# A change to a kernel

A Trainium2 kernel in Tile. Each change is traced through the code before it is run; then its result is given, and at the end why.

## The inputs

From the reference program:

~~~python
D_MODEL = 1024
BATCH = 1
SEQ = 256
DEPTH = 2
GRID_W = 64
CTX_LEN = 256
NORM_EPS = 1e-6
N_MOD = 6
D_RNN = 1024
LRU_HEADS = 16
LRU_BW = D_RNN // LRU_HEADS
LRU_C = 8.0
CONV_W = 4
CONV_LEFT = 2
RET_HEADS = 8
RET_DK = 64
RET_DV = 128
RET_CHUNK = 128
ATT_HEADS = 16
ATT_KV_HEADS = 4
ATT_HD = 64
ATT_WIN = 128
ATT_BLOCK = 128
ROPE_BASE = 10000.0
N_GROUPS = 4
EXPERTS_PER_GROUP = 8
N_EXPERTS = N_GROUPS * EXPERTS_PER_GROUP
TOP_K = 2
D_EXPERT = 512
MOE_BLOCK = 128
N_BRANCHES = 3
IN_SPLITS = (D_RNN, D_RNN, RET_HEADS * RET_DK, RET_HEADS * RET_DK, RET_HEADS * RET_DV,
             RET_HEADS * RET_DV, ATT_HEADS * ATT_HD, ATT_KV_HEADS * ATT_HD, ATT_KV_HEADS * ATT_HD,
             N_BRANCHES * D_MODEL)
D_IN = sum(IN_SPLITS)
CTX_STATE_PARTS = (0, 3, 4, 7, 8)
kernel_name = 'hybrid_lru_retention_swa_hmoe_dit'
~~~

The reference program's inputs, by name, type and shape:

~~~text
x: float32 [1, 256, 1024]
c: float32 [1, 1024]
ctx: float32 [1, 256, 1024]
c_ctx: float32 [1024]
w_mod: float32 [2, 1024, 6144]
b_mod: float32 [2, 6144]
norm1_g: float32 [2, 1024]
norm2_g: float32 [2, 1024]
w_in: float32 [2, 1024, 9728]
lru_conv_w: float32 [2, 4, 1024]
lru_conv_b: float32 [2, 1024]
lru_wa: float32 [2, 2, 16, 64, 64]
lru_ba: float32 [2, 2, 1024]
lru_wx: float32 [2, 2, 16, 64, 64]
lru_bx: float32 [2, 2, 1024]
lru_lambda: float32 [2, 2, 1024]
ret_lambda: float32 [2, 2, 8]
attn_sink: float32 [2, 16]
w_branch_a: float32 [2, 1024, 1024]
w_branch_b: float32 [2, 1024, 1024]
w_branch_c: float32 [2, 1024, 1024]
w_out: float32 [2, 1024, 1024]
router_group_w: float32 [2, 1024, 4]
router_group_b: float32 [2, 4]
router_expert_w: float32 [2, 1024, 32]
router_expert_b: float32 [2, 32]
expert_w_gate: float32 [2, 32, 1024, 512]
expert_w_up: float32 [2, 32, 1024, 512]
expert_w_down: float32 [2, 32, 512, 1024]
final_norm_g: float32 [1024]
~~~

## The kernel

This version passes the check below. Parts that the changes do not touch are left out, as marked.

~~~python
import collections
import math
from contextlib import ExitStack
import numpy as np
import concourse.bass as bass
import concourse.tile as tile
from concourse import mybir
from concourse._compat import with_exitstack
F32 = mybir.dt.float32
F32R = mybir.dt.float32r
I32 = mybir.dt.int32
AF = mybir.ActivationFunctionType
ALU = mybir.AluOpType
AX = mybir.AxisListType
P = 128
D = 1024
KT = D // P
SEG = 256
DEPTH = 2
EPS = 1e-6
D_IN = 9728
C_AX, C_AY, C_BQ, C_BK, C_BV, C_BG, C_CQ, C_CK, C_CV, C_GATE = (
    0, 1024, 2048, 2560, 3072, 4096, 5120, 6144, 6400, 6656)
NE = 32
DE = 512
CAP = 64
NEG = -1e30
RET_ORDER = [[[], [], [], [], ["k0", "q0", "v0", "g0", "v1", "g1", "k1", "q1", "v2", "g2", "v3", "g3"]],
             [["k0"], ["v0"], ["v1"], ["v2"], ["k1", "q0", "g0", "q1", "g1", "g2", "v3", "g3"]]]
RET_ORDER = [[[(s[0], int(s[1])) for s in part] for part in parts] for parts in RET_ORDER]
def _const_table():
    f32 = np.float32
    cols, at = [], {}
    def put(name, a):
        a = np.asarray(a, f32).reshape(P, -1)
        at[name] = (sum(c.shape[1] for c in cols), a.shape[1])
        cols.append(a)
    def inv(dim):
        return (f32(10000.0) ** (-(np.arange(0, dim, 2, dtype=f32) / f32(dim)))).astype(f32)
    pos = np.arange(SEG, dtype=f32)
    p = np.arange(P)
    dd = p % 64
    row, col = np.floor(pos / 64).astype(f32), (pos % 64).astype(f32)
    base = np.where((dd < 32)[:, None], row[None, :], col[None, :]).astype(f32)
    def rot(half):
        r = np.zeros((P, P), f32)
        for m in range(P):
            if m % (2 * half) < half:
                r[m + half, m] = -1.0
            else:
                r[m - half, m] = 1.0
        return r
# ... lines 53 to 70 left out
def body(ctx: ExitStack, tc: tile.TileContext, A, cst, at, out):
    nc = tc.nc
    sb = ctx.enter_context(tc.tile_pool(name="sb", bufs=1))
    psp = ctx.enter_context(tc.tile_pool(name="psp", bufs=8, space=bass.MemoryType.PSUM))
    BUFS = {"uT": 4, "yhl": 4, "y32": 2, "mg": 2, "raw": 2, "ws": 6, "dc": 1, "t4": 7, "t2": 11, "da": 1}
    SIZE = {"uT": 2048, "yhl": 2048, "y32": 2048, "mg": 2048, "raw": 2048, "ws": 1024, "dc": 2048, "t4": 1024,
            "t2": 512, "da": 640}
    cnt = [0]
    def T(tag, shape, dt=F32, name=None):
        cnt[0] += 1
        n = int(np.prod(shape[1:]))
        if tag in BUFS:
            assert n <= SIZE[tag], (tag, shape)
            return sb.tile(list(shape), dt, tag=tag, bufs=BUFS[tag], name=f"{name or tag}_{cnt[0]}",
                           padded_shape=[P, *shape[1:]] if shape[0] != P else None)
        return sb.tile(list(shape), dt, tag=tag, name=f"{name or tag}_{cnt[0]}")
    def S(shape, dt=F32, name="sm", bufs=2):
        cnt[0] += 1
        return sb.tile(list(shape), dt, tag=name, bufs=bufs, name=f"{name}_{cnt[0]}")
    def PS(shape, name="ps"):
        cnt[0] += 1
        return psp.tile(list(shape), F32, tag="ps", bufs=8, name=f"{name}_{cnt[0]}")
    act, dve, pool, pe = nc.scalar, nc.vector, nc.gpsimd, nc.tensor
    NCOL, NDR, NDA = cst.shape[1], at["cosa"][0], at["id"][0]
    cs = sb.tile([P, NCOL - NDA], F32, tag="cst", name="cst")
    nc.sync.dma_start(cs, cst[:, NDA:])
    dcs = {}
    def load_tables():
        dcs["r"] = T("dc", [P, NDR], name="dcr")
        nc.sync.dma_start(dcs["r"], cst[:, :NDR])
        dcs["a"] = T("da", [P, at["am"][0] - NDR], name="dca")
        nc.sync.dma_start(dcs["a"], cst[:, NDR:at["am"][0]])
    def load_mask():
        am = T("t2", [P, 2, P], name="am")
        nc.sync.dma_start(am, cst[:, at["am"][0]:NDA].rearrange("p (t n) -> p t n", t=2))
        dve.tensor_copy(amr, am)
    def C(name):
        o, n = at[name]
        if o >= NDA:
            return cs[:, o - NDA:o - NDA + n]
        return dcs["r"][:, o:o + n] if o < NDR else dcs["a"][:, o - NDR:o - NDR + n]
    amr = sb.tile([P, 2, P], F32R, tag="amr", name="amr")
    ident = C("id")
    identr = sb.tile([P, P], F32R, tag="identr", name="identr")
    dve.tensor_copy(identr, ident)
    ones = sb.tile([P, P], F32, tag="ones", name="ones")
    dve.memset(ones, 1.0)
    mhalf = sb.tile([P, 16], F32, tag="mhalf", name="mhalf")
    dve.memset(mhalf, -0.5)
    def rsqrt(dst, src, scale, n):
        pool.tensor_scalar(dst, src, scale, EPS, op0=ALU.mult, op1=ALU.add)
        pool.tensor_tensor(dst, dst, mhalf[:, :n].rearrange("p (a b) -> p a b", b=dst.shape[2])
                           if len(dst.shape) == 3 else mhalf[:, :n], op=ALU.pow)
    hd = tc.dram_tile([SEG, D], F32, name="h_dram")
    def src_rows(L, t):
        if L == 0:
            return A["ctx"][0, t * P:(t + 1) * P] if t < 2 else A["x"][0, (t - 2) * P:(t - 1) * P]
        return hd[(t - 2) * P:(t - 1) * P]
    class Dense:
        def __init__(self, seq):
            self.seq, self.at, self.raws, self.parts = seq, 0, {}, {}
        def load(self, upto):
            for i in range(len(self.raws), min(upto + 1, len(self.seq))):
                w2d, c0 = self.seq[i]
                self.raws[i] = T("raw", [P, 8, 256])
                nc.sync.dma_start(self.raws[i], w2d[:, c0:c0 + 256].rearrange("(k p) n -> p k n", p=P))
        def split(self, upto):
            for i in range(len(self.parts), min(upto + 1, len(self.seq))):
                self.load(i)
                raw, his, los = self.raws[i], [], []
                for kh in range(2):
                    hi = T("ws", [P, 4, 256], F32R, name="whi")
                    lo = T("ws", [P, 4, 256], F32R, name="wlo")
                    act.copy(hi, raw[:, 4 * kh:4 * kh + 4])
                    dve.tensor_sub(lo, raw[:, 4 * kh:4 * kh + 4], hi.bitcast(F32))
                    his.append(hi)
                    los.append(lo)
                self.parts[i] = his, los
        def ahead(self):
            self.load(self.at + 1)
            self.split(self.at)
        def step(self):
            i = self.at
            self.at += 1
            self.split(i)
            self.load(i + 2)
            self.split(i + 1)
            return self.parts[i]
        def T(self, x, n0, n1):
            xhi, xlo = x
            his, los = self.step()
            ps = [PS([P, n1 - n0], "pT") for _ in range(2)]
            for kh in range(2):
                for j in range(2):
                    for k in range(4):
                        kk = 4 * kh + k
                        wh, wl = his[kh][:, k, j * P:(j + 1) * P], los[kh][:, k, j * P:(j + 1) * P]
                        pe.matmul(ps[j], wh, xhi(kk)[:, n0:n1], start=kk == 0, stop=False)
                        pe.matmul(ps[j], wh, xlo(kk)[:, n0:n1], start=False, stop=False)
                        pe.matmul(ps[j], wl, xhi(kk)[:, n0:n1], start=False, stop=kk == 7)
                    tick()
            return ps
        def first(self, x):
# ... lines 174 to 176 left out
            for kh in range(2):
# ... lines 178 to 180 left out
                for c in range(2):
                    hi = T("ws", [P, 4, 256], F32R, name="whi")
                    lo = T("ws", [P, 4, 256], F32R, name="wlo")
                    act.copy(hi, self.raws[c][:, 4 * kh:4 * kh + 4])
                    dve.tensor_sub(lo, self.raws[c][:, 4 * kh:4 * kh + 4], hi.bitcast(F32))
                    parts.append((hi, lo))
                if kh:
                    self.at = 2
# ... lines 189 to 203 left out
        def N(self, x, t0, t1):
# ... lines 205 to 207 left out
            for b in range(t0 // 2, t1 // 2):
                ps = PS([P, 2, 256], "pN")
                for i in range(2):
# ... lines 211 to 217 left out
                    tick()
                res.append(ps)
            return res
    def dense_list(L):
        w, seq = A["w_in"][L], []
        at_ = {"k": C_BK, "q": C_BQ, "v": C_BV, "g": C_BG}
        for c in range(5):
            if c < 4:
                seq += [(w, C_AX + 256 * c), (w, C_AY + 256 * c)]
            seq += [(w, at_[op] + 256 * i) for op, i in RET_ORDER[L][c]]
        def br(x, nm):
            return [s for dc in range(4) for s in ((w, C_GATE + D * x + 256 * dc), (A[nm][L], 256 * dc))]
        def cq(g):
            return [(w, C_CQ + 256 * g)]
# ... lines 232 to 236 left out
    sT = sb.tile([P, 8, 32], F32, tag="sT", name="sT")
# ... lines 238 to 245 left out
    hs = {}
    for t in range(4):
        hs[t] = T("t4", [P, D], name="h0")
        nc.sync.dma_start(hs[t], src_rows(0, t))
    def load_mod0(i, half, kq, tag):
        w = T(tag, [P, 4, 512], name="wmod")
        nc.sync.dma_start(w, A["w_mod"][0, :, i * D + 512 * half:i * D + 512 * half + 512]
                          .rearrange("(p k) n -> p k n", k=8)[:, 4 * kq:4 * kq + 4])
        return w
    def load_mod(L, i, kq, tag):
        w = T(tag, [P, 2, D], name="wmod")
        nc.sync.dma_start(w, A["w_mod"][L, :, i * D:(i + 1) * D]
                          .rearrange("(p k) n -> p k n", k=8)[:, 2 * kq:2 * kq + 2])
        return w
    def load_bias(L, i):
        bt = T("t2", [P, SEG], name="bmod")
        pool.memset(bt, 0.0)
        for m in range(2):
            src = A["b_mod"][L, i * D:(i + 1) * D]
            if L == 0 and i < 2:
                nc.sync.dma_start(bt[m::32, :].rearrange("g (h n) -> g h n", h=2),
                                  src.rearrange("(h g n) -> g h n", h=2, g=4))
            else:
                nc.sync.dma_start(bt[m::32, :], src.rearrange("(g n) -> g n", g=4))
        return bt
    wmod, bmod = {}, {}
    rows, lam_all = [T("t2", [96, P], name="rows") for _ in range(DEPTH)], T("t2", [P, 64], name="lam")
    sinkb = sb.tile([P, 32], F32, tag="sinkb", name="sinkb")
    def load_small(n):
        if n == 2:
            for dst, nm in ((lam_all[:, 32:64], "ret_lambda"), (sinkb, "attn_sink")):
                nc.sync.dma_start(dst, bass.AP(tensor=A[nm].tensor, offset=A[nm].offset, ap=[[0, P], [1, 32]]))
            return
        L = 0 if n < 2 else 1
        for o, nr, nm in (((0, 8, "norm1_g"), (8, 32, "lru_conv_w"), (40, 8, "lru_conv_b")) if n == 0 else
                          ((48, 16, "lru_ba"), (64, 16, "lru_bx"), (80, 16, "lru_lambda")) if n == 1 else
                          ((0, 8, "norm1_g"), (8, 32, "lru_conv_w"), (40, 8, "lru_conv_b"), (48, 16, "lru_ba"),
                           (64, 16, "lru_bx"), (80, 16, "lru_lambda"))):
            src = A[nm][L] if len(A[nm].shape) == 2 else A[nm][L].rearrange("j d -> (j d)")
            nc.sync.dma_start(rows[L][o:o + nr, :], src.rearrange("(r c) -> r c", c=P))
# ... lines 286 to 295 left out
    def vectors(L):
        ps = PS([P, 96])
        pe.transpose(ps, rows[L], ident[:96, :96])
        vt = sb.tile([P, 96], F32, tag=f"vec{L}", name=f"vec{L}")
        dve.tensor_copy(vt, ps)
        dve.tensor_scalar(vt[:, 48:80], vt[:, 48:80], 0.5, None, op0=ALU.mult)
        dve.tensor_copy(lam_all[:, 16 * L:16 * L + 16], vt[:, 80:96])
        vec.append(vt)
    sp = sb.tile([P, 64], F32, tag="sp", name="sp")
    spm = sb.tile([P, 2, 32], F32, tag="spm", name="spm")
    nsp = sb.tile([P, 32], F32, tag="nsp", name="nsp")
    def softplus():
        mx, ab, kf, r, e, w = (T("t2", [P, 64], name=f"spx{i}") for i in range(6))
        ki = T("t2", [P, 64], I32, name="spi")
        MAGIC = 12582912.0
# ... lines 311 to 364 left out
    def mod_half(half):
# ... lines 366 to 373 left out
        for i in (1, 0):
# ... lines 375 to 380 left out
            dve.tensor_copy(modT[0][i][:, :, 4 * half:4 * half + 4].rearrange("p m g -> p g m"),
                            pt.rearrange("p (g x) -> p g x", g=4)[:, :, 0:2])
    def bcast(dst, dram_row):
        nc.sync.dma_start(dst, bass.AP(tensor=dram_row.tensor, offset=dram_row.offset, ap=[[0, P], [1, D]]))
    soon, pend, fills, ticks, rate = collections.deque(), collections.deque(), [iter(())], [0], [1.0]
    def tick():
        ticks[0] += 1
        while soon:
            soon.popleft()()
        for _ in range(int(ticks[0] * rate[0]) - int((ticks[0] - 1) * rate[0])):
            if pend:
                pend.popleft()()
        if ticks[0] % 4:
            next(fills[0], None)
    def drain():
        while soon:
            soon.popleft()()
        while pend:
            pend.popleft()()
    def staged(units, step):
        rows = collections.defaultdict(list)
        for u, stages in enumerate(units):
            for off, order, fn in stages:
                rows[u * step + off].append((order, u, fn))
        return [[f for _, _, f in sorted(rows[n], key=lambda r: r[:2])] for n in range(min(rows), max(rows) + 1)]
    def push(rows):
        for fs in rows:
            pend.append(lambda fs=fs: [f() for f in fs])
    def split(dst_hi, dst_lo, src):
        act.copy(dst_hi, src)
        dve.tensor_sub(dst_lo, src, dst_hi.bitcast(F32))
# ... lines 412 to 414 left out
        def rest():
            pr = PS([P, SEG], "prot")
            pe.matmul(pr, C("rot" + kind), x[:, SEG:], start=True, stop=True)
            tmp = T("t2", [P, SEG], name="rtmp")
            dve.tensor_mul(tmp, pr, C("sin" + kind))
            dve.tensor_mul(x[:, SEG:], x[:, SEG:], C("cos" + kind))
            dve.tensor_add(x[:, SEG:], x[:, SEG:], tmp)
            if then:
                then(x)
        soon.append(rest)
        return x
    def rms_scale(x, junk):
        ss = S([P, 1], name="ss", bufs=4)
        act.activation(junk, x, AF.Square, accum_out=ss)
        rs = S([P, 1], name="rs", bufs=4)
        rsqrt(rs, ss, 1.0 / D, 1)
        return rs
    def norm1(L, hs):
        xs = {}
        xt = [T("uT", [P, 2, D], name="xn") for _ in range(2)]
# ... lines 435 to 464 left out
        def modulate(half, n):
            if early:
                mod_half(half)
            s1, ck = modT[L][0], slice(4 * half, 4 * half + n)
            dve.scalar_tensor_tensor(a1[:, :, ck], modT[L][1][:, :, ck], 1.0, vt[:, None, ck].to_broadcast([P, 2, n]),
                                     op0=ALU.add, op1=ALU.mult)
            for k in range(4 * half, 4 * half + n):
                u = us[k] if early else T("t2", [P, 4, P], name="u")
                act.activation(u[:, 0:2], us[k][:, 0:2], AF.Identity, scale=a1[:, 1, k:k + 1], bias=s1[:, 1, k:k + 1])
                dve.tensor_scalar(u[:, 2:4], us[k][:, 2:4], a1[:, 0, k:k + 1], s1[:, 0, k:k + 1],
                                  op0=ALU.mult, op1=ALU.add)
                split(hi[k // 4][:, k % 4], lo[k // 4][:, k % 4], u.rearrange("p t n -> p (t n)"))
# ... lines 477 to 483 left out
    def load_lru_w(L, c):
        wb = lru_w[L, c] = T("t4", [P, 2, 4, P], name="lruw")
        ms = pool.memset(wb, 0.0)
        if L and c == 0:
            tc.keep_in_program_order(ms)
        for di in range(2):
            for ty, nm in enumerate(("lru_wa", "lru_wx")):
                for par in range(2):
                    nc.sync.dma_start(
                        wb[64 * par:64 * par + 64, :, 2 * di + ty, 64 * par:64 * par + 64],
                        A[nm][L, di, 4 * c + par:4 * c + 4:2].rearrange("k i j -> i k j"))
    def lru(L, dn, u, q0, between):
        vt = vec[L]
        y = [T("y32", [P, 4, 512], name="ya") for _ in range(2)]
        for c in range(4):
            lru_block(L, dn, u, q0, vt, y, c)
            between(c)
        return y
# ... lines 502 to 505 left out
        px, py = dn.first(x) if dn.at == 0 and q0 == 0 else (dn.T(x, 0, 512), None)
# ... lines 507 to 537 left out
        py = py or dn.T(x, q0, 512)
# ... lines 539 to 549 left out
        def root():
            act.activation(st["T"], st["T"], AF.Sqrt, scale=-1.0)
# ... lines 552 to 575 left out
    def retention(L, dn, x, q0):
# ... lines 577 to 597 left out
        def score(h, jt):
            d, r = H[h], slice(64 * (h % 2), 64 * (h % 2) + 64)
            if jt == 0:
                d["sA"] = T("t2" if L else "t4", [P, 2, 512 - q0], name="rsA")
            ps = PS([P, 512], "prs")
            pe.matmul(ps[:, q0:], d["k"][r, jt * P:(jt + 1) * P], d["q"][r, q0:], start=True, stop=True)
            o = P - P * jt
            dve.tensor_mul(d["sA"][:, jt].rearrange("p (s n) -> p s n", n=SEG),
                           ps.rearrange("p (s n) -> p s n", s=2)[:, s0:], d["tab"][:, s0:, o:o + SEG])
        def score_lat(h):
            d, r = H[h], slice(64 * (h % 2), 64 * (h % 2) + 64)
            sB = d["sB"] = T("t2", [P, 2, SEG], name="rsB")
            ps = PS([P, 2, SEG], "prs2")
            for jt in range(2):
                pe.matmul(ps[:, jt], d["k"][r, SEG + jt * P:SEG + (jt + 1) * P], d["q"][r, SEG:], start=True, stop=True)
            for jt in range(2):
                o = P - P * jt
                dve.tensor_mul(sB[:, jt], ps[:, jt], d["tab"][:, 0, o:o + SEG])
        def value(h, ts):
            d, hh = H[h], h % 2
            if "py" not in d:
                d["py"] = PS([P, 4, P], "pry")
            for t in ts:
                ops = [(d["sA"][:, jt, (t - t0) * P:(t - t0 + 1) * P], jt) for jt in range(2)]
                if t >= 2:
                    ops += [(d["sB"][:, jt, (t - 2) * P:(t - 1) * P], 2 + jt) for jt in range(2)]
                for n, (sc, kt) in enumerate(ops):
                    pe.matmul(d["py"][:, t], sc, d["v"][:, kt, hh * P:(hh + 1) * P], start=n == 0, stop=n == len(ops) - 1)
# ... lines 626 to 639 left out
        def put(h):
            d, hh = H[h], h % 2
            if "y" not in st:
                st["y"] = [T("y32", [P, 4, 512], name="yb") for _ in range(2)]
            pt = PS([P, 4, P], "pryT")
            for t in range(t0, 4):
                pe.transpose(pt[:, t], d["sg"][:, t - t0, hh * P:(hh + 1) * P], ident)
            act.activation(st["y"][h // 4][:, h % 4, q0:], pt[:, t0:].rearrange("p t n -> p (t n)"), AF.Copy, scale=0.5)
# ... lines 648 to 652 left out
        K, Q, V = {}, {}, {}
        def keys(c):
            pk = dn.T(x, 0, 512)
            kt = T("t4", [P, 2, 512], name="rk2") if L else [T("t2", [P, 512], name="rk") for _ in range(2)]
            for i in range(2):
                K[2 * c + i] = rope_T(pk[i], 0.125, 0, "r", "rk", dst=kt[:, i] if L else kt[i])
        def queries(c):
            pq = dn.T(x, q0, 512)
            for i in range(2):
                Q[2 * c + i] = rope_T(pq[i], 1.0, q0, "r", "rq")
        def values(pr):
            V[pr] = T("t4", [P, 4, 256], name="rv")
            for b, ps in enumerate(dn.N(x, 0, 4)):
                act.copy(V[pr][:, 2 * b:2 * b + 2], ps)
        def gates(pr):
            sg = T("t2", [P, 2, 256], name="rg") if L else T("t4", [P, 4, 256], name="rg")
            for b, ps in enumerate(dn.N(x, t0, 4)):
                o = sg[:, 2 * b:2 * b + 2]
                act.activation(o, ps, AF.Tanh, scale=0.5)
                dve.scalar_tensor_tensor(o, o, 1.0, ps, op0=ALU.add, op1=ALU.mult)
            for hh in range(2):
                H[2 * pr + hh].update(k=K[pr], q=Q[pr], v=V[pr], sg=sg)
            n = 6 if pr else 7
            push(rows[:n] if pr < 3 else rows)
            del rows[:n]
        run = {"k": keys, "q": queries, "v": values, "g": gates}
        def early(c):
            for op, i in RET_ORDER[L][c]:
                run[op](i)
        def late(steps):
            for n, (op, i) in enumerate(RET_ORDER[L][4]):
                run[op](i)
                if n == (5 if L else 1):
                    push(steps)
            return st
        return early, late
    def attention(L, dn, x, q0):
        t0 = q0 // P
        pk = dn.T(x, 0, 512)
        ks, ys, Q = [], {}, [None] * 4
# ... lines 693 to 733 left out
        def scale(d, ts):
            nt, pr, e = len(ts), d["p"], d["e"]
            dve.tensor_add(e[:, :nt], e[:, :nt], d["s"][:, :nt])
            dve.reciprocal(e[:, :nt], e[:, :nt])
            for i in range(nt):
                n = 512 // nt
                dve.tensor_scalar(pr[:, i * n:(i + 1) * n], pr[:, i * n:(i + 1) * n], e[:, i:i + 1], None, op0=ALU.mult)
        def flip(d, on_act):
            pt = PS([P, 4, P], "pat")
            for j in range(4):
                pe.transpose(pt[:, j], d["p"][:, j * P:(j + 1) * P], ident)
            d["pT"] = T("t2", [P, 4, P], name="apT")
            if on_act:
                act.copy(d["pT"], pt)
            else:
                dve.tensor_copy(d["pT"], pt)
        def value(G, pTs, g, hg):
            if hg == 0:
                G["py"] = PS([P, 4, P], "pay")
            nk = len(pTs[0])
            for kt in range(nk):
                for i in range(2):
                    pe.matmul(G["py"][64 * i:64 * i + 64, hg], v[:, kt, g * 64:g * 64 + 64], pTs[i][kt],
                              start=kt == 0, stop=kt == nk - 1, tile_position=(0, 64 * i))
# ... lines 758 to 771 left out
        def unit(d, g, hg, ts, more):
            units.append([(0, 0, lambda: score(d, g, hg, ts)), (1, 3, lambda: scale(d, ts)),
                          (2, 2, lambda n=len(units): flip(d, n % 2 == 0))] + more)
        for g in range(4):
            for s in range(q0 // SEG, 2):
                G = {}
                for hg in range(4):
                    ds = [{} for _ in range(1 if s == 0 else 2)]
                    def val(G=G, ds=ds, g=g, hg=hg, s=s):
                        value(G, [[ds[0]["pT"][:, 2 * i + kt] for kt in range(2)] for i in range(2)] if s == 0
                              else [[d["pT"][:, kt] for kt in range(4)] for d in ds], g, hg)
                    for i, d in enumerate(ds):
                        more = []
                        if i == len(ds) - 1:
                            more = [(3, 1, val)]
                            if hg == 3:
                                more.append((4, 4, lambda a=(G, g, s): put(*a)))
                        unit(d, g, hg, (0, 1) if s == 0 else (2 + i,), more)
        rows = staged(units, 1)
        per = 7 if q0 else 11
        def parts(qr, res):
            q = T("t4", [P, 2, 512], F32R, name="aq2")
            for hh in range(2):
                r, o = slice(64 * hh, 64 * hh + 64), slice(64 - 64 * hh, 128 - 64 * hh)
                act.copy(q[r, hh, q0:], qr[r, q0:])
                dve.tensor_sub(q[o, hh, q0:], qr[r, q0:], q[r, hh, q0:].bitcast(F32))
            res.append(q)
        def query(g):
            pq = dn.T(x, q0, 512)
            Q[g] = []
            for i in range(2):
                rope_T(pq[i], 0.125, q0, "a", "aq", lambda qr: parts(qr, Q[g]))
            push(rows[per * g:per * g + per] if g < 3 else rows[per * g:])
        return ys, query
    def split_y(y, q0, tag="yhl"):
        res = {}
        def part(k):
            if not res.get(k // 4):
                res[k // 4] = [T(tag[k // 4] if isinstance(tag, tuple) else tag, [P, 4, 512], F32R, name="y" + nm)
                               for nm in ("hi", "lo")]
            hi, lo = res[k // 4]
            yy = y() if callable(y) else y
            tc.keep_in_program_order(act.copy(hi[:, k % 4, q0:], yy[k // 4][:, k % 4, q0:]))
            dve.tensor_sub(lo[:, k % 4, q0:], yy[k // 4][:, k % 4, q0:], hi[:, k % 4, q0:].bitcast(F32))
        get = (lambda k: res[k // 4][0][:, k % 4]), (lambda k: res[k // 4][1][:, k % 4])
        return get, [[lambda k=k: part(k), lambda k=k: part(k + 1)] for k in range(0, 8, 2)]
    def gate(dn, u, q0):
        ths = []
        for p in dn.T(u, q0, 512):
            th = T("t2", [P, 512 - q0], name="gth")
            act.activation(th, p, AF.Tanh, scale=0.5)
            ths.append(th)
        return ths
    def product(x, dc, dn, y, ths, q0, mg):
        pb = dn.T(y, q0, 512)
        for j in range(2):
            d = 2 * dc + j
            dst = mg[d // 4][:, d % 4, q0:]
            if x == 0:
                dve.scalar_tensor_tensor(dst, ths[j], 1.0, pb[j], op0=ALU.add, op1=ALU.mult)
            else:
                dve.scalar_tensor_tensor(ths[j], ths[j], 1.0, pb[j], op0=ALU.add, op1=ALU.mult)
                dve.tensor_add(dst, dst, ths[j])
    def by_block(v):
        return v.rearrange("p (k q) -> p q k", k=8)
    def out_proj(L, dn, mm, q0, ex):
        t0 = q0 // P
        m2 = T("mg", [P, 2, D], name="mod2")
        for m in range(2 if L == 0 else 1):
            bcast(m2[:, m], mod_d[L][2][m])
        a2 = T("mg", [P, 2, D], name="a2")
        g2 = T("t4", [P, D], name="g2")
        bcast(g2, A["norm2_g"][L])
        for m in range(2 if L == 0 else 1):
            bcast(a2[:, m], mod_d[L][4][m])
            dve.scalar_tensor_tensor(a2[:, m], a2[:, m], 1.0, g2, op0=ALU.add, op1=ALU.mult)
        hs, vs, ss = {}, {}, S([P, 4, 4], name="vss", bufs=1)
        for t in range(t0, 4):
            hs[t] = T("t4", [P, D], name="h")
            nc.sync.dma_start(hs[t], src_rows(L, t))
        if L == 0:
            v01 = T("uT", [P, 2, D], name="v01")
            vs = {t: v01[:, t] for t in range(2)}
        vs.update((t, T("t4", [P, D], name="v")) for t in (2, 3))
        for nch in range(4):
            ps = dn.N(mm, t0, 4)
            if nch < 2:
                ex.load((7 if nch else 3) if L else (5 if nch else 1))
            for b in range(t0 // 2, 2):
                for i in range(2):
                    t = 2 * b + i
                    tmp = T("t2", [P, 256], name="otmp")
                    cc = slice(256 * nch, 256 * nch + 256)
                    dve.scalar_tensor_tensor(tmp, ps[b - t0 // 2][:, i], 0.5, m2[:, 1 - b, cc], op0=ALU.mult, op1=ALU.mult)
                    dve.tensor_add(hs[t][:, cc], hs[t][:, cc], tmp)
                    q = slice(32 * nch, 32 * nch + 32)
                    dve.tensor_mul(by_block(vs[t])[:, q], hs[t][:, cc].rearrange("p (q k) -> p q k", k=8),
                                   a2[:, 1 - b, cc].rearrange("p (q k) -> p q k", k=8))
                    act.activation(tmp, hs[t][:, cc], AF.Square, accum_out=ss[:, t, nch:nch + 1])
        return hs, vs, ss
    def onehot(R, qd, NTL):
        OH = T("ws", [P, NTL, 4, CAP], F32R, name="OH")
        dve.tensor_tensor(OH, C("io")[:, None, None, :].to_broadcast([P, NTL, 4, CAP]),
                          R[:, :, 4 * qd:4 * qd + 4].unsqueeze(3).to_broadcast([P, NTL, 4, CAP]), op=ALU.is_equal)
        return OH
    def norm2_router(L, vs, ss, q0, ex):
        t0 = q0 // P
        NTL = 4 - t0
        s2, s2n = T("raw", [P, 2, D], name="s2"), T("raw", [P, 2, D], name="s2n")
        for m in range(2 if L == 0 else 1):
            bcast(s2n[:, m], mod_d[L][3][m])
            pool.tensor_copy(by_block(s2[:, m]), s2n[:, m].rearrange("p (q k) -> p q k", k=8))
        da = T("da", [P, 288 + NTL * NE], name="rt")
        wr = da[:, :288].rearrange("p (k n) -> p k n", k=8)
        R = da[:, 288:288 + NTL * NE].rearrange("p (t n) -> p t n", t=NTL)
        W2 = S([P, NTL, NE, 2], F32R, name="W2", bufs=1)
        nc.sync.dma_start(wr[:, :, 0:4], A["router_group_w"][L].rearrange("(p k) n -> p k n", p=P))
        nc.sync.dma_start(wr[:, :, 4:36], A["router_expert_w"][L].rearrange("(p k) n -> p k n", p=P))
        br = S([P, 36], name="br", bufs=1)
        for o, n, nm in ((0, 4, "router_group_b"), (4, 32, "router_expert_b")):
            s = A[nm][L]
            nc.sync.dma_start(br[:, o:o + n], bass.AP(tensor=s.tensor, offset=s.offset, ap=[[0, P], [1, n]]))
        ex.load(10 if L else 8)
        vh = [T("uT", [P, 2, D], F32R, name="vhi") for _ in range(NTL // 2)]
        vl = [T("uT", [P, 2, D], F32R, name="vlo") for _ in range(NTL // 2)]
        lg = T("t2", [P, NTL, 36], name="lg")
        def part(tl, eng):
            hi, lo, v = vh[tl // 2][:, tl % 2], vl[tl // 2][:, tl % 2], vs[t0 + tl]
            tc.keep_in_program_order(act.copy(hi, v))
            tc.keep_in_program_order(eng.tensor_sub(lo, v, hi.bitcast(F32)))
# ... lines 902 to 909 left out
        for b in range(NTL // 2):
            vT = {}
            for tl in (2 * b, 2 * b + 1):
                for kh in range(2):
# ... lines 914 to 917 left out
                    vT[tl, kh] = T("t2", [P, 4, P], name="vT")
                    (dve.tensor_copy if kh and t0 + tl > 1 else act.copy)(vT[tl, kh], ps)
            for tl in (2 * b, 2 * b + 1):
                for k in range(8):
# ... lines 922 to 926 left out
        def t3(n, name, tag=None):
            return T("t2", [P, NTL, n], name=name) if tag else S([P, NTL, n], name=name, bufs=1)
        def first_max(val, n, name):
            mx = t3(1, name + "m")
            dve.tensor_reduce(mx, val, axis=AX.X, op=ALU.max)
            eq = t3(n, name + "e")
            dve.tensor_tensor(eq, val, mx.to_broadcast([P, NTL, n]), op=ALU.is_equal)
            cand = t3(n, name + "c")
            io = C("io")[:, None, :n].to_broadcast([P, NTL, n])
            dve.scalar_tensor_tensor(cand, eq, -1000.0, io, op0=ALU.mult, op1=ALU.add)
            mn = t3(1, name + "n")
            dve.tensor_reduce(mn, cand, axis=AX.X, op=ALU.min)
            dve.tensor_tensor(eq, cand, mn.to_broadcast([P, NTL, n]), op=ALU.is_equal)
            return eq, mx
# ... lines 941 to 956 left out
        M = T("t2", [P, NTL + 1, NE], name="M")
# ... lines 958 to 966 left out
        OH = onehot(R, 0, NTL)
        RT = T("t2", [NE, NTL, P], F32R, name="RT")
# ... lines 969 to 989 left out
        W = t3(NE, "Wf", 1)
# ... lines 991 to 997 left out
        dve.tensor_scalar(nb, ct, float(CAP), None, op0=ALU.is_gt)
# ... lines 999 to 1007 left out
        dve.tensor_scalar(ov, R, float(CAP), None, op0=ALU.is_gt)
        V = t3(NE, "V", 1)
        dve.tensor_add(V, R, bs[:, None, :].to_broadcast([P, NTL, NE]))
        dve.tensor_mul(V, V, ov)
        V12 = S([P, NTL, 2], name="V12", bufs=1)
        for i, Mx in enumerate((M1, M2)):
            dve.tensor_mul(Wt, V, Mx)
            dve.tensor_reduce(V12[:, :, i:i + 1], Wt, axis=AX.X, op=ALU.add)
        w12 = S([P, NTL, 2], name="w12", bufs=1)
        dve.tensor_copy(w12[:, :, 0:1], w1)
        dve.tensor_copy(w12[:, :, 1:2], w2)
        ni = S([1, 1], I32, name="ni", bufs=1)
        dve.tensor_copy(ni, en[0:1, NE - 1:NE])
        return dict(OH=OH, vh=vh, vl=vl, R=R, RT=RT, W2=W2, V12=V12, w12=w12, en=en, ni=ni, NTL=NTL, t0=t0)
    class Experts:
        def __init__(self, L, slots):
            self.L, self.slots, self.tiles = L, slots, []
            self.again = [t for t in slots if t[-1] != "*"]
            order = []
            for p in range(NE // 2):
                order += [(p, "gate"), (p, "up")]
                if p % (NE // 4):
                    order.append((p - 1, "down"))
                if (p + 1) % (NE // 4) == 0:
                    order.append((p, "down"))
            self.seq = [(2 * p + g, kind, kh) for p, kind in order for kh in range(2) for g in range(2)]
        def tag(self, i):
            n = len(self.slots)
            return self.slots[i].strip("*") if i < n else self.again[(i - n) % len(self.again)]
        def load(self, n):
            for i in range(len(self.tiles), min(n, len(self.seq))):
                e, kind, kh = self.seq[i]
                src = A["expert_w_" + kind][self.L, e].rearrange("(p k) n -> p k n", p=P)
                tag, ks = self.tag(i), []
                nt = 2 if tag in ("ws", "t4") else 1
                per = src.shape[1] // 2 // nt
                for t in range(nt):
                    w = T(tag, [P, per, src.shape[2]], name="we")
                    k0 = per * (nt * kh + t)
                    nc.sync.dma_start(w, src[:, k0:k0 + per])
                    ks += [w[:, k] for k in range(per)]
                self.tiles.append(ks)
        def get(self, e0, kind):
            i = self.seq.index((e0, kind, 0))
            self.load(i + 4)
            return [self.tiles[i + g] + self.tiles[i + 2 + g] for g in range(2)]
    def swiglu(pg, pu, wsl, n):
        th = T("t2", [P, DE], name="mth")
        act.activation(th[:n], pg[:n], AF.Tanh, scale=0.5)
        dve.scalar_tensor_tensor(th[:n], th[:n], 1.0, pg[:n], op0=ALU.add, op1=ALU.mult)
        hh = T("t2", [P, DE], name="mh")
        dve.scalar_tensor_tensor(hh[:n].rearrange("p (f q) -> p q f", f=4), th[:n].rearrange("p (q f) -> p q f", f=4),
                                 wsl[:n], pu[:n].rearrange("p (q f) -> p q f", f=4), op0=ALU.mult, op1=ALU.mult)
        return hh
    def moe(L, r, ex, hs):
        NTL, t0 = r["NTL"], r["t0"]
        vh, vl, R, RT, W2 = r["vh"], r["vl"], r["R"], r["RT"], r["W2"]
        acc, NP = [], NE // 2
        keep = tc.keep_in_program_order
        def mm(*a, **k):
            keep(pe.matmul(*a, **k))
        if L:
            m5 = [T("t4", [P, D], name="mod5") for _ in range(NTL // 2)]
            for m in range(NTL // 2):
                bcast(m5[m], mod_d[L][5][m])
        ex.load(len(ex.slots))
        OHs, xTs, sels, sl, hTs, ys = {}, {}, {}, {}, {}, {}
        def select(p):
            sels[p] = T("t2", [NE, 2, CAP], F32R, name="sel")
            dve.tensor_copy(sels[p], ident[:NE, 2 * p:2 * p + 2].unsqueeze(2).to_broadcast([NE, 2, CAP]))
        def gather(qd, kh):
            if kh == 0:
                OHs[qd] = r["OH"] if qd == 0 else onehot(R, qd, NTL)
                xTs[qd] = []
            OHf = OHs[qd].rearrange("p t e s -> p t (e s)")
            xT = T("ws", [P, 4, 256], name="xT")
            xTs[qd].append(xT)
            for kp in (2 * kh, 2 * kh + 1):
                ps = PS([P, 2, 256], "pxT")
                for i in range(2):
                    k = 2 * kp + i
                    n = 0
                    for tl in range(NTL):
                        for vv in (vh, vl):
                            mm(ps[:, i], vv[tl // 2][:, tl % 2, k * P:(k + 1) * P], OHf[:, tl],
                                      start=n == 0, stop=n == 2 * NTL - 1)
                            n += 1
                (act.copy if kp % 2 else dve.tensor_copy)(xT[:, 2 * (kp % 2):2 * (kp % 2) + 2], ps)
        def slots(p):
# ... lines 1097 to 1107 left out
            OHT = T("t2", [P, NTL * P], F32R, name="OHT")
            dve.tensor_scalar(OHT, prb, C("ip"), None, op0=ALU.is_equal)
            sl[p] = wsl, OHT
        def into(p):
            xT, pgu = xTs[p // 2], []
            for kind in ("gate", "up"):
                wts = ex.get(2 * p, kind)
                ps = PS([P, DE], "p" + kind)
                for k in range(8):
                    if p == 0 and kind == "gate" and k == 4:
                        gather(0, 1)
                    for g in range(2):
                        o = p % 2 * P + 64 * g
                        mm(ps[64 * g:64 * g + 64], xT[k // 4][:, k % 4, o:o + 64],
                                  wts[g][k], start=k == 0, stop=k == 7, tile_position=(0, 64 * g))
                pgu.append(ps)
            if p == 0:
                slots(0)
            hTs[p] = swiglu(*pgu, sl[p][0], P)
        def flip(p):
            pt = PS([P, 4, P], "phT")
            for f in range(4):
                keep(pe.transpose(pt[:, f], hTs[p][:, f * P:(f + 1) * P], ident))
            hTs[p] = T("t2", [P, 4, P], name="hT")
            act.copy(hTs[p], pt)
        def down(p):
            wts, hT = ex.get(2 * p, "down"), hTs.pop(p)
            yh, yl = T("t4", [P, D], F32R, name="myh"), T("t4", [P, D], F32R, name="myl")
            ys[p] = yh, yl
            for half in range(2):
                cc = slice(512 * half, 512 * half + 512)
                pd = PS([P, 512], "pdn")
                for f in range(4):
                    for g in range(2):
                        mm(pd[64 * g:64 * g + 64], hT[:, f, 64 * g:64 * g + 64], wts[g][f][:, cc],
                                  start=f == 0, stop=f == 3, tile_position=(0, 64 * g))
                rows_out(yh[:, cc], yl[:, cc], pd, cc, P)
        def rows_out(yh, yl, pd, cc, n):
            y = pd
            if L:
                y = T("t2", [n, 512], name="my")
                dve.tensor_mul(y, pd, m5[0][:n, cc])
            act.copy(yh, y)
            dve.tensor_sub(yl, y, yh.bitcast(F32))
        def combine(p):
            (yh, yl), OHT = ys.pop(p), sl.pop(p)[1]
            last = p >= NP - 2 and not L
            if p == NP - 2 and not L:
                for tl in range(NTL):
                    a, h = acc[tl // 2][:, tl % 2], hs[t0 + tl]
                    dve.tensor_mul(a, a, m5[1 if t0 + tl < 2 else 0])
                    dve.tensor_add(h, h, a)
            if not acc and not L:
                acc.extend(T("mg", [P, 2, D], name="acc") for _ in range(NTL // 2))
            for half in range(2):
                cc = slice(512 * half, 512 * half + 512)
                for tl in range(NTL):
                    ps = PS([P, 512], "pcb")
                    mm(ps, OHT[:, tl * P:(tl + 1) * P], yh[:, cc], start=True, stop=False)
                    mm(ps, OHT[:, tl * P:(tl + 1) * P], yl[:, cc], start=False, stop=True)
                    if L:
                        h = hs[t0 + tl][:, cc]
                        dve.tensor_add(h, h, ps)
                        continue
                    dst = acc[tl // 2][:, tl % 2, cc]
                    if last:
                        h = hs[t0 + tl][:, cc]
                        dve.tensor_mul(dst, ps, m5[1 if t0 + tl < 2 else 0][:, cc])
                        (pool if tl < NTL // 2 else dve).tensor_add(h, h, dst)
                    elif p == 0:
                        dve.tensor_copy(dst, ps)
                    else:
                        dve.tensor_add(dst, dst, ps)
        gather(0, 0)
        select(0)
        for p in range(NP):
            if p == NP - 2 and L == 0:
                m5 = [T("ws", [P, D], name="mod5") for _ in range(NTL // 2)]
                for m in range(NTL // 2):
                    bcast(m5[m], mod_d[L][5][m])
            if p == NP // 2:
                down(p - 1)
                combine(p - 1)
                ex.load(12 * p + 4)
                moe_rest(L, r, [hs[t0 + tl] if L else acc[tl // 2][:, tl % 2] for tl in range(NTL)], rows_out)
                gather(p // 2, 0)
                gather(p // 2, 1)
                select(p)
                slots(p)
            if p + 1 < NP and p + 1 != NP // 2:
                select(p + 1)
            into(p)
            if p % (NP // 2):
                down(p - 1)
            flip(p)
            if p + 1 < NP and p + 1 != NP // 2:
                if p % 2:
                    gather((p + 1) // 2, 0)
                    gather((p + 1) // 2, 1)
                slots(p + 1)
            if p % (NP // 2):
                combine(p - 1)
        down(NP - 1)
        combine(NP - 1)
    def moe_rest(L, r, dsts, rows_out):
        NTL, vh, vl, V12, w12 = r["NTL"], r["vh"], r["vl"], r["V12"], r["w12"]
        base = S([P, 1], name="base", bufs=1)
        dve.memset(base, 0.0)
        nblk = nc.values_load(r["ni"][0:1, 0:1], min_val=0, max_val=NTL * P * 2 // CAP)
        with tc.For_i(0, nblk, 1):
            ef = S([P, NE], name="ef", bufs=1)
            dve.tensor_scalar(ef, r["en"], float(CAP), base, op0=ALU.mult, op1=ALU.is_le)
            e1 = S([P, 1], name="e1f", bufs=1)
            dve.tensor_reduce(e1, ef, axis=AX.X, op=ALU.add)
            ei = S([1, 1], I32, name="ei", bufs=1)
            dve.tensor_scalar(ei, e1[0:1], float(NE - 1), None, op0=ALU.min)
            ev = nc.sync.value_load(ei[0:1, 0:1], min_val=0, max_val=NE - 1)
            vb = S([P, NTL, 2], name="vb", bufs=1)
            dve.tensor_scalar(vb, V12, base, None, op0=ALU.subtract)
            oh = [T("t2", [P, NTL, CAP], name="xoh") for _ in range(2)]
# ... lines 1228 to 1231 left out
            for i in range(2):
                for tl in range(NTL):
                    pe.matmul(pw[:, 0:1], oh[i][:, tl], w12[:, tl, i:i + 1], start=i + tl == 0,
                              stop=i == 1 and tl == NTL - 1)
            wsl = S([CAP, 1], name="xwsl", bufs=1)
            dve.tensor_scalar(wsl, pw[:, 0:1], 0.5, None, op0=ALU.mult)
# ... lines 1238 to 1243 left out
            OHT = T("t2", [CAP, NTL, P], F32R, name="xOHT")
# ... lines 1245 to 1256 left out
            for kind in ("gate", "up"):
                ps = PS([CAP, DE], "xp" + kind)
                for kq in range(4):
                    w = T("ws", [P, 2, DE], name="xw")
                    nc.sync.dma_start(w, A["expert_w_" + kind][L, bass.ds(ev, 1)]
                                      .rearrange("a (p k) n -> p (a k) n", p=P)[:, 2 * kq:2 * kq + 2])
                    for k in range(2):
                        pe.matmul(ps, xT[:, 2 * kq + k], w[:, k], start=kq + k == 0, stop=kq == 3 and k == 1)
                pgu[kind] = ps
            hh = swiglu(pgu["gate"], pgu["up"], wsl, CAP)
# ... lines 1267 to 1270 left out
            act.copy(hT, pt)
            wd = [T("ws", [P, D], name="xwd") for _ in range(4)]
            for f in range(4):
                nc.sync.dma_start(wd[f], A["expert_w_down"][L, bass.ds(ev, 1)]
                                  .rearrange("a (p k) n -> p (a k) n", p=P)[:, f])
            yh, yl = T("t4", [CAP, D], F32R, name="xyh"), T("t4", [CAP, D], F32R, name="xyl")
            for half in range(2):
                cc = slice(512 * half, 512 * half + 512)
# ... lines 1279 to 1291 left out
    def mod_steps():
        for L, i in [(0, 2), (0, 4), (0, 3), (0, 5)] + [(1, i) for i in range(6)]:
            yield from mod_vec(L, i)
    fills[0] = mod_steps()
    for L in range(DEPTH):
        q0 = 0 if L == 0 else SEG
        dn = dns[L]
        if L == 0:
            load_lru_w(0, 0)
        u = norm1(L, hs)
        if L:
            dn.split(0)
# ... lines 1304 to 1312 left out
        for _ in fills[0]:
            pass
        mg = [T("mg", [P, 4, 512], name="mg") for _ in range(2)]
        for dc in range(4):
            product(0, dc, dn, ya, gate(dn, u, q0), q0, mg)
        drain()
        yb, steps = split_y(yb["y"], q0)
# ... lines 1320 to 1323 left out
        query(1)
        for dc in range(4):
            product(1, dc, dn, yb, gate(dn, u, q0), q0, mg)
            if dc < 2:
                query(dc + 2)
        rate[0] = 1.0
        drain()
        yc, steps = split_y(yc["y"], q0)
        push(steps)
        mm, steps = split_y(mg, q0, ("y32", "uT"))
        for dc in range(4):
            ths = gate(dn, u, q0)
            drain()
            product(2, dc, dn, yc, ths, q0, mg)
            if dc:
                push(steps[:2] if dc == 1 else steps[dc:dc + 1])
        drain()
        if L == 0:
            ex = Experts(L, ["dc"] + ["yhl"] * 4 + ["y32"] * 2 + ["ws*", "raw", "mg*", "mg*", "raw", "t4*"])
        else:
            ex = Experts(L, ["uT"] * 2 + ["dc"] + ["yhl"] * 4 + ["y32"] * 2 + ["ws*"] + ["raw"] * 2 + ["mg", "mg", "t4*"])
        hs, vs, ss = out_proj(L, dn, mm, q0, ex)
        r = norm2_router(L, vs, ss, q0, ex)
        if L == 1:
            fg = T("t4", [P, D], name="fg")
            bcast(fg, A["final_norm_g"])
        moe(L, r, ex, hs)
        if L == 0:
            for t in (2, 3):
                nc.sync.dma_start(src_rows(1, t), hs[t])
            dns[1].load(1)
    halves, fs = [slice(512 * n, 512 * n + 512) for n in range(2)], S([P, 2, 2], name="fss", bufs=1)
    for n, cc in enumerate(halves):
        for t in (2, 3):
            junk = T("t2", [P, 512], name="junk")
            act.activation(junk, hs[t][:, cc], AF.Square, accum_out=fs[:, t - 2, n:n + 1])
    for t in (2, 3):
        rs, rt = S([P, 1], name="ss", bufs=4), S([P, 1], name="rs", bufs=4)
        dve.tensor_reduce(rs, fs[:, t - 2], axis=AX.X, op=ALU.add)
        rsqrt(rt, rs, 1.0 / D, 1)
        for cc in halves:
            dve.scalar_tensor_tensor(hs[t][:, cc], hs[t][:, cc], rt, fg[:, cc], op0=ALU.mult, op1=ALU.mult)
            nc.sync.dma_start(out[0, (t - 2) * P:(t - 1) * P, cc], hs[t][:, cc])
_INS = ['x', 'c', 'ctx', 'c_ctx', 'w_mod', 'b_mod', 'norm1_g', 'norm2_g', 'w_in', 'lru_conv_w', 'lru_conv_b',
        'lru_wa', 'lru_ba', 'lru_wx', 'lru_bx', 'lru_lambda', 'ret_lambda', 'attn_sink', 'w_branch_a',
        'w_branch_b', 'w_branch_c', 'w_out', 'router_group_w', 'router_group_b', 'router_expert_w',
        'router_expert_b', 'expert_w_gate', 'expert_w_up', 'expert_w_down', 'final_norm_g']
def kernel(**inputs):
    import numpy as _np
# ... lines 1373 to 1378 left out
    for name in _INS:
        a = _np.ascontiguousarray(inputs[name])
        arrays[f"in_{name}_dram"] = a
        aps[name] = nc.dram_tensor(f"in_{name}_dram", a.shape, _mybir.dt.from_np(a.dtype), kind="ExternalInput").ap()
    table, at = _const_table()
    arrays["in_const_dram"] = table
    cst = nc.dram_tensor("in_const_dram", table.shape, _mybir.dt.from_np(table.dtype), kind="ExternalInput").ap()
    out = nc.dram_tensor("out_0_dram", (1, SEG, D), F32, kind="ExternalOutput").ap()
# ... lines 1387 to 1391 left out
~~~

## The check

Each version is built for the chip and then run in the instruction-level simulator with its race detector on. The run must end, and the outputs must be finite and agree with the reference within bounds. A version can fail by a data race, a semaphore race, a deadlock, NaN or inf, wrong values, a read of memory that it has not written, or a refusal by the build. The simulator fills memory that was never written with NaN and refuses most reads of bytes that still belong to an earlier tile. Tile gives a tile its slot at its first write; tiles of one tag take their slots in the order in which the code first writes them, while other ready work may be reordered; a deadlock over slots is found when the kernel is built.

## Change 1, to the kernel above

~~~diff
--- before.py
+++ after.py
@@ -122,6 +122,7 @@
         pool.tensor_tensor(dst, dst, mhalf[:, :n].rearrange("p (a b) -> p a b", b=dst.shape[2])
                            if len(dst.shape) == 3 else mhalf[:, :n], op=ALU.pow)
     hd = tc.dram_tile([SEG, D], F32, name="h_dram")
+    hx = tc.dram_tile([2 * SEG, D], F32, name="h_mid_dram")
     def src_rows(L, t):
         if L == 0:
             return A["ctx"][0, t * P:(t + 1) * P] if t < 2 else A["x"][0, (t - 2) * P:(t - 1) * P]
@@ -1022,7 +1023,6 @@
     class Experts:
         def __init__(self, L, slots):
             self.L, self.slots, self.tiles = L, slots, []
-            self.again = [t for t in slots if t[-1] != "*"]
             order = []
             for p in range(NE // 2):
                 order += [(p, "gate"), (p, "up")]
@@ -1031,14 +1031,17 @@
                 if (p + 1) % (NE // 4) == 0:
                     order.append((p, "down"))
             self.seq = [(2 * p + g, kind, kh) for p, kind in order for kh in range(2) for g in range(2)]
-        def tag(self, i):
-            n = len(self.slots)
-            return self.slots[i].strip("*") if i < n else self.again[(i - n) % len(self.again)]
+            self.tags, ring = [], collections.deque(slots)
+            for i in range(len(self.seq)):
+                t = ring.popleft()
+                self.tags.append(t.strip("*+"))
+                if t[-1] != "*" and not (t[-1] == "+" and i >= 140):
+                    ring.append(t)
         def load(self, n):
             for i in range(len(self.tiles), min(n, len(self.seq))):
                 e, kind, kh = self.seq[i]
                 src = A["expert_w_" + kind][self.L, e].rearrange("(p k) n -> p k n", p=P)
-                tag, ks = self.tag(i), []
+                tag, ks = self.tags[i], []
                 nt = 2 if tag in ("ws", "t4") else 1
                 per = src.shape[1] // 2 // nt
                 for t in range(nt):
@@ -1070,6 +1073,9 @@
             m5 = [T("t4", [P, D], name="mod5") for _ in range(NTL // 2)]
             for m in range(NTL // 2):
                 bcast(m5[m], mod_d[L][5][m])
+        else:
+            for t in range(4):
+                nc.sync.dma_start(hx[t * P:(t + 1) * P], hs[t])
         ex.load(len(ex.slots))
         OHs, xTs, sels, sl, hTs, ys = {}, {}, {}, {}, {}, {}
         def select(p):
@@ -1180,11 +1186,18 @@
                         dve.tensor_add(dst, dst, ps)
         gather(0, 0)
         select(0)
+        fg = None
         for p in range(NP):
+            if p == NP - 1 and L:
+                fg = T("t4", [P, D], name="fg")
+                bcast(fg, A["final_norm_g"])
             if p == NP - 2 and L == 0:
                 m5 = [T("ws", [P, D], name="mod5") for _ in range(NTL // 2)]
                 for m in range(NTL // 2):
                     bcast(m5[m], mod_d[L][5][m])
+                for t in range(4):
+                    hs[t] = T("t4", [P, D], name="h")
+                    nc.sync.dma_start(hs[t], hx[t * P:(t + 1) * P])
             if p == NP // 2:
                 down(p - 1)
                 combine(p - 1)
@@ -1209,6 +1222,7 @@
                 combine(p - 1)
         down(NP - 1)
         combine(NP - 1)
+        return fg
     def moe_rest(L, r, dsts, rows_out):
         NTL, vh, vl, V12, w12 = r["NTL"], r["vh"], r["vl"], r["V12"], r["w12"]
         base = S([P, 1], name="base", bufs=1)
@@ -1339,15 +1353,12 @@
                 push(steps[:2] if dc == 1 else steps[dc:dc + 1])
         drain()
         if L == 0:
-            ex = Experts(L, ["dc"] + ["yhl"] * 4 + ["y32"] * 2 + ["ws*", "raw", "mg*", "mg*", "raw", "t4*"])
+            ex = Experts(L, ["dc"] + ["yhl"] * 4 + ["y32"] * 2 + ["ws*", "raw", "mg*", "mg*", "raw", "t4+", "t4+"])
         else:
-            ex = Experts(L, ["uT"] * 2 + ["dc"] + ["yhl"] * 4 + ["y32"] * 2 + ["ws*"] + ["raw"] * 2 + ["mg", "mg", "t4*"])
+            ex = Experts(L, ["uT"] * 2 + ["dc"] + ["yhl"] * 4 + ["y32"] * 2 + ["ws*"] + ["raw"] * 2 + ["mg", "mg", "t4+"])
         hs, vs, ss = out_proj(L, dn, mm, q0, ex)
         r = norm2_router(L, vs, ss, q0, ex)
-        if L == 1:
-            fg = T("t4", [P, D], name="fg")
-            bcast(fg, A["final_norm_g"])
-        moe(L, r, ex, hs)
+        fg = moe(L, r, ex, hs)
         if L == 0:
             for t in (2, 3):
                 nc.sync.dma_start(src_rows(1, t), hs[t])
~~~

### Trace

1. Hunks in order.
- `hx = tc.dram_tile([2 * SEG, D], ...)`: a new DRAM tile of 512 × 1024 fp32.
- `Experts.__init__` drops `self.again`; `tag(i)` becomes a precomputed list `self.tags`, built from a deque. An entry ending in "*" leaves after one use; an entry ending in "+" leaves at its first use with i >= 140.
- `load` reads `self.tags[i]`.
- `moe`, L = 0: four `nc.sync.dma_start(hx[...], hs[t])` before `ex.load(len(ex.slots))`.
- `moe`, p = 15, L = 1: `fg` takes a "t4" slot. At p = 14, L = 0: `hs[t] = T("t4", ...)` and a load from `hx`, four times. `return fg` is added.
- Main body: slot lists with "t4+" (two entries for L = 0, one for L = 1); the earlier `fg` allocation goes; `fg = moe(...)`.

2. The tag list for L = 0. `seq` has 16 × 3 × 4 = 192 entries. The 14 slots are dc, yhl×4, y32×2, ws*, raw, mg*, mg*, raw, t4+, t4+. After the first pass the ring holds 11: dc, yhl×4, y32×2, raw×2, t4×2. The t4 entries are i = 12, 13, then 23, 24, 34, 35, ..., 133, 134, and last 144, 145, which are not re-appended. The ring then has 9 entries and never empties. `strip("*+")` turns "t4+" into "t4", so `nt = 2 if tag in ("ws", "t4")` still holds. A gate piece is [P, 2, 512] and a down piece is [P, 1, 1024]; both are 1024 elements, equal to SIZE["t4"].

3. The tag list for L = 1. There are 15 slots, and after the first pass 14 remain. The t4 entries are i = 14, 28, 42, 56, 70, 84, 98, 112, 126 and finally 140. Each takes two t4 tiles.

4. Indices per p. p = 0 takes 0-7, p = 1 takes 8-19, p = 2 takes 20-31, and p = 7 takes 80-91 with down(7) at 92-95. Then p = 8 takes 96-103, p = 9 takes 104-115, p = 12 takes 140-151, p = 13 takes 152-163, p = 14 takes 164-175 and p = 15 takes 176-191. The last t4 entry of either layer therefore belongs to p = 12.

5. Question: are seven t4 slots enough for L = 0 at the start? `out_proj` takes g2, four h and v for t = 2, 3, which is seven, as before. The last printed reader of g2 is the `a2` product, and the v tiles end at the printed `part` split and the router. The h tiles are last read by the new stores to `hx`. `ex.load(14)` then wants four t4 tiles for i = 12, 13. All the readers that free slots come earlier in the code, so the requests are met. Those four are used by `into(1)`, before `down(0)` writes yh and yl.

6. A middle trip for L = 0: i = 23 is the last tile of gate(2) and i = 24 the first of up(2). Both are read in `into(2)`. `combine(0)` has run in code order by then. The pairs never put more than four expert tiles beside two y tiles, so six of seven are used.

7. Question: does the reload at p = 14 meet tiles that can only be freed later? In trip 13 `down(12)` is followed by `combine(12)`, which pops and reads ys[12]. No t4 expert entry exists past 145, read in `into(12)`. So zero older tiles are needed when the four h tiles take their slots. `down(13)` then adds two (six), and `combine(13)` ends them in the same trip. In trip 15 `down(14)` takes the seventh slot and one of the freed ones; `combine(14)` follows; `down(15)` follows that. No cycle arises.

8. Question: is any name still bound to the old h tiles? `hs` is the dictionary returned by `out_proj`; `hs[t] = ...` changes it in place. `combine` looks up `hs[t0 + tl]` when called, and its first use for L = 0 is at p = 14, called in trip 15, after the reload. `moe_rest` gets `acc` for L = 0, since the list picks `hs` only `if L`. Thereafter `src_rows(1, t)` and `norm1(1, hs)` see the new tiles. All four keys 0 to 3 exist because q0 = 0.

9. Question: can the load from `hx` overtake its store? The Trainium skill's DMA page says that sharing an engine or queue does not order two such DMAs; only the full completion semaphore does. `hx` is a `tc.dram_tile`, so Tile records the write and the read over the same rows and emits that wait. `hd` already relies on the same tracking: it is stored after layer 0 and read in `out_proj` of layer 1. Rows `t * P:(t + 1) * P` for t = 0..3 fill 512 exactly. The copy is fp32 to fp32, so no bits change.

10. The dynamic loop for L = 0. `ex.load(12 * p + 4)` at p = 8 gives tiles up to 99. i = 96, 97 are y32 and 98, 99 are raw. No t4 tile crosses the loop, where "xyh" and "xyl" take two.

11. The dynamic loop for L = 1, the tightest point. Crossing it are hs[2], hs[3], m5[0] and the pair for i = 98: five. ys[7] is gone after `combine(p - 1)`. The printed loop lines take "xyh" and "xyl", giving seven of seven. Lines inside the loop are partly left out; the printed ones show no third t4 tile, and xT of 8 × 64 elements would fit t2. Each iteration's pair dies inside the iteration. The layer-0 figure before the change was six, so only one slot of margin is lost.

12. Ordinary trips for L = 1. i = 28 falls at the first tile of `down(1)`, loaded after `combine(0)`. Live are hs 2, m5 1, expert 2, then y1's 2: seven. The expert pair is read by the same `down`, and y1 ends in `combine(1)`. i = 14 is read in `into(1)`. i = 140 is read in `into(12)`. At p = 15 `fg` joins hs 2 and m5 1, making four, and y takes two more: six.

13. `fg`: for L = 0 `moe` returns None and nothing reads it. For L = 1 `bcast` writes the whole tile before the closing loop reads `fg[:, cc]`. `final_norm_g` has 1024 entries, matching `[1, D]`.

14. Other tags. "mg*" is still used once for L = 0 (i = 9, 10, gate of p = 1), read in `into(1)` before `acc` is first written in `combine(0)`. The early calls `ex.load(1)`, `(5)`, `(8)` cover dc, yhl, y32 and ws*, unchanged. No PSUM use, semaphore or compute operand is altered.

15. Weighing. No certain fault appears. The riskiest access is the `hx` reload, closed by `hx` being a tracked DRAM tile; next is the full t4 tag across the L = 1 loop, closed by two printed tiles beside five. The forecast is a pass, with the remaining doubt on slot deadlock in left-out loop lines.

Verdict before the run: it passes the check (chance of passing: 85 in 100).

### Result

The version passed the check. It also gave the right result on a Trainium2 chip.

## Why change 1 passed

A near version deadlocked:

~~~text
DeadlockException: Deadlock detected!
Tile xw_3487_18421 (needed by I-18337, BassTileLoopBlock from kernel.py::1231) is waiting for a slot of tag 'ws' of pool 'sb' (bufs=6); only 2 of that tag's slots are held (by we_3470_18317, we_3471_18319), but this control-flow block can't start until as many are free as its body uses.
Tile we_3551_18668 (needed by I-18669, InstDMACopy from kernel.py::1050) is waiting for a slot of tag 'yhl' of pool 'sb' (bufs=4); all of that tag's slots are held by we_3467_18311, we_3548_18662, we_3549_18664, we_3550_18666.
[cut]
~~~

From that version to this one:

~~~diff
--- before.py
+++ after.py
@@ -872,5 +872,5 @@
         return hs, vs, ss
     def onehot(R, qd, NTL):
-        OH = T("ws" if NTL > 2 else "t2", [P, NTL, 4, CAP], F32R, name="OH")
+        OH = T("ws", [P, NTL, 4, CAP], F32R, name="OH")
         dve.tensor_tensor(OH, C("io")[:, None, None, :].to_broadcast([P, NTL, 4, CAP]),
                           R[:, :, 4 * qd:4 * qd + 4].unsqueeze(3).to_broadcast([P, NTL, 4, CAP]), op=ALU.is_equal)
@@ -1356,5 +1356,5 @@
             ex = Experts(L, ["dc"] + ["yhl"] * 4 + ["y32"] * 2 + ["ws*", "raw", "mg*", "mg*", "raw", "t4+", "t4+"])
         else:
-            ex = Experts(L, ["uT"] * 2 + ["dc"] + ["yhl"] * 4 + ["y32"] * 2 + ["ws"] + ["raw"] * 2 + ["mg", "mg", "t4+"])
+            ex = Experts(L, ["uT"] * 2 + ["dc"] + ["yhl"] * 4 + ["y32"] * 2 + ["ws*"] + ["raw"] * 2 + ["mg", "mg", "t4+"])
         hs, vs, ss = out_proj(L, dn, mm, q0, ex)
         r = norm2_router(L, vs, ss, q0, ex)
~~~

The easiest place to break is `with tc.For_i(0, nblk, 1)` at L = 1. Just before it, `ex.load(12 * p + 4)` with p = 8 has requested tiles 0 to 99, and 96 to 99 are gate pieces first read by `into(8)`, after the loop. The message gives the rule: the block "can't start until as many are free as its body uses".

With "ws*" the ws entry serves i = 9 only. The ring of 14 then gives 96 and 97 mg, 98 t4, 99 uT. The printed holders of ws (`OH`, `xT`, i = 9) are all read before the loop, so the body's `xw` and `xwd` tiles find six slots free. For t4, `hs` 2, `m5` 1 and the pair of 98 hold five of seven, leaving the two that `xyh` and `xyl` need.

In the near version plain "ws" kept 15 entries recurring, so i = 9, 24, ..., 99 were ws. Entry 99 takes two tiles, likely `we_3470` and `we_3471`. The loop waits for their slots, while their reader in `into(8)` stands behind the loop. The yhl line likely follows: `we_3467` would be i = 96, also read only after the loop. The `onehot` line does not decide this: its tiles written before the loop are read before it.

The trace in hindsight. The forecast was right. Step 11 decided it: it counted t4 across the L = 1 loop as seven of seven, which recounts correctly and is the t4 half of the block rule. It did not count ws there, the tag on which the near version died; step 14 only calls the early "ws*" load unchanged.

Step 14 is false in "No PSUM use, semaphore or compute operand is altered": for L = 0, `combine` at p = 14 and 15 now adds into four new t4 tiles, and step 9 itself adds a wait between the `hx` store and load. The tag counts of steps 2, 3, 4, 10 and 12 recount as written.

The pass settles the doubt of step 11 about left-out loop lines: the build found no slot deadlock. The `hx` reload also ran correctly, and the chip run gave the right result.

To carry over. When a change alters which pool tags a prefetch ring reuses, list the tiles requested before a dynamic loop and read after it, and for each of their tags check that the loop body's slots are still free.
